# A change to a kernel

A Trainium2 kernel in raw Bass. Each change is traced through the code before it is run; then its result is given, and at the end why.

## The inputs

From the reference program:

~~~python
D_MODEL = 1024
BATCH = 1
SEQ = 256
DEPTH = 1
NSA_WIDTH = D_MODEL // 2
POOL_WIDTH = D_MODEL // 4
SGU_WIDTH = D_MODEL // 4
MIX_WIDTH = NSA_WIDTH + POOL_WIDTH + SGU_WIDTH
NSA_HEADS = 8
NSA_KV_GROUPS = 2
HEADS_PER_GROUP = NSA_HEADS // NSA_KV_GROUPS
HEAD_DIM = NSA_WIDTH // NSA_HEADS
KV_WIDTH = NSA_KV_GROUPS * HEAD_DIM
GATE_WIDTH = NSA_HEADS * 3
CMP_STRIDE = 16
CMP_LEN = 2 * CMP_STRIDE
CMP_HIDDEN = 2 * HEAD_DIM
SEL_BLOCK = 64
SEL_TOPK = 16
N_LOCAL_SEL = 2
SEL_RATIO = SEL_BLOCK // CMP_STRIDE
SEL_AGG = (1.0, 2.0, 2.0, 2.0, 1.0)
FORCE_SCORE = 1e9
WINDOW = 512
Q_BLOCK = 128
REL_BUCKETS = 32
REL_MAX_DIST = 1024
POOL_WINDOWS = (2, 4, 8, 16)
POOL_GROUPS = len(POOL_WINDOWS)
POOL_CH = POOL_WIDTH // POOL_GROUPS
SGU_GROUPS = 4
SGU_CH = SGU_WIDTH // SGU_GROUPS
SGU_CHUNK = 128
IN_WIDTHS = (NSA_WIDTH, KV_WIDTH, KV_WIDTH, KV_WIDTH, KV_WIDTH, KV_WIDTH, KV_WIDTH,
             GATE_WIDTH, POOL_WIDTH, SGU_WIDTH, SGU_WIDTH)
MEM_LEN = 256
def setup_inputs(seed=0):
    out = dict(first_inputs(seed))
    for name, value in second_inputs(seed + 1).items():
        if name != "x":
            out[name + "_2"] = value
    return out
def setup_inputs(seed=0):
    import zlib
    import numpy as np
    out = dict(_drawn_inputs(seed))
    spreads = {}
    factors = {'cmp_b1': 8.0,
     'cmp_b2': 8.0,
     'sgu_norm_b': 8.0,
     'conv_b': 6.864,
     'mlstm_head_norm_w_2': 7.432}
    for name, (base, spread) in spreads.items():
        noise = np.random.default_rng([zlib.crc32(name.encode()), seed]).standard_normal(out[name].shape)
        drawn = base * np.exp(spread * noise) if base else spread * noise
        out[name] = __import__('jax').numpy.asarray(drawn.astype(out[name].dtype))
    for name, factor in factors.items():
        out[name] = (out[name] * factor).astype(out[name].dtype)
    return out
~~~

## The kernel

This version passes the check below. Parts that the changes do not touch are left out, as marked.

~~~python
from contextlib import ExitStack
import concourse.bass as bass
from concourse import mybir
F32 = mybir.dt.float32
F32R = mybir.dt.float32r
ALU = mybir.AluOpType
ACT = mybir.ActivationFunctionType
AX = mybir.AxisListType
P = 128
S = 256
META = 16
T = META + S
D = 1024
KT = D // P
# ... lines 15 to 19 left out
E_TILES = 16
# ... lines 21 to 27 left out
EDGE, PITCH, FRAME = 48, 320, 64
X_EDGE, X_PITCH, M_EDGE = EDGE, PITCH, 16
LONG_EDGE, CONV_EDGE = 32, 16
SLOTS = 4
AHEAD = SLOTS - 1
_LAYOUT = [("kc", 1), ("vc", 1), ("vsw", 2), ("ks", 1), ("kw", 1), ("qa", 1), ("cmp", 4), ("qb", 3), ("gates", 1), ("sgu_v", 2), ("sgu_u", 2),
           ("pool", 2), ("mk", 8), ("sgu_mix", 0), ("pool_mix", 0), ("w_out", 8), ("mv", 4), ("mq", 8), ("mv2", 4),
           ("mo", 8), ("up", 44), ("down", 22), ("conv_in", 64), ("conv_out", 16), ("lgates", 1), ("lk", 8),
           ("lq", 8), ("lv", 16), ("oz", 32), ("lout", 16)]
CHUNK = {}
NCHUNKS = 0
for _name, _n in _LAYOUT:
    CHUNK[_name] = NCHUNKS
    NCHUNKS += _n
_TILES = dict(sgu_v=1, cmp=1, vsw=1, sgu_mix=1, pool_mix=2, mv=2, mv2=2, mo=2, down=2, conv_out=8, lout=2, oz=8)
TILE = {}
_t = 0
for _name, _n in _LAYOUT:
    TILE[_name] = _t
# ... lines 47 to 72 left out
L_META, L_FIRST, L_SECOND = slice(0, S), slice(S, 2 * S), slice(2 * S, L_PARTS)
# ... lines 74 to 76 left out
def span(k, w):
    return slice(k * w, (k + 1) * w) if isinstance(k, int) else bass.ds(k * w, w)
# ... lines 79 to 96 left out
def build(nc, weights, x_in, mem_in, meta_in, params, final_gain, rel_bias, onehot, out, bias_rows):
    with ExitStack() as ctx:
# ... lines 99 to 108 left out
        XH = sb("XH", [P, KT, X_PITCH], F32R)
        XL = sb("XL", [P, KT, X_PITCH], F32R)
# ... lines 111 to 114 left out
        AH = sb("AH", [P, FRAME + E_TILES * PITCH], F32R)
        AL = sb("AL", [P, FRAME + E_TILES * PITCH], F32R)
# ... lines 117 to 121 left out
        SQ = sb("SQ", [P, KT, T])
        root = sb("root", [P, T // STRIPS])
        rstd = sb("rstd", [P, T])
# ... lines 125 to 206 left out
        lq = sqv[:, 0:2048].rearrange("p (a b) -> p a b", a=KT)
# ... lines 208 to 210 left out
        VHI, VLO = [heads_of(part) for part in (XH, XL)], [heads_of(part) for part in (AH, AL)]
        mh_flat, ml_flat = MH_all[:, M_EDGE:M_EDGE + KT * S], ML_all[:, M_EDGE:M_EDGE + KT * S]
        def v_meta(h, rows=slice(0, META_ROWS)):
            return mh_flat[rows, h * L_COLS:(h + 1) * L_COLS] if h < 3 else ml_flat[rows, 0:L_COLS]
        PL = mh_flat[:, 3 * L_COLS:3 * L_COLS + S + P]
# ... lines 216 to 255 left out
        rf_zero, sum_ready, cmp_hidden, cmp_copied, rest_pool = (
            sem("rf_zero"), sem("sum_ready"), sem("cmp_hidden"), sem("cmp_copied"), sem("rest_pool"))
# ... lines 258 to 263 left out
        hi_ready, lo_ready, chunk_done = sem("hi_ready"), sem("lo_ready"), sem("chunk_done")
# ... lines 265 to 272 left out
        normed, normed_hi, normed_lo = sem("normed"), sem("normed_hi"), sem("normed_lo")
# ... lines 274 to 310 left out
        def acc(t):
            return ACC[t % 2]
        def wide_acc(name, r, w):
            return acc(TILE[name] + r)[:, 0:w] if r < 2 else SC[:, (r - 2) * 512:(r - 2) * 512 + w]
        def pool_part(r, j):
            rows = slice(r * HD, (r + 1) * HD)
            return rows, acc(TILE["pool_mix"] + r)[rows, j * S:(j + 1) * S]
        def out_acc(m):
            return (SC[:, 0:S], SC[:, 512:512 + S], OB[0][:, 0:S])[m] if m < EARLY else acc(TILE["w_out"] + m)[:, 0:S]
# ... lines 320 to 329 left out
        def freed(ins, t):
            ins.then_inc(evacuated[t % 2], 1)
# ... lines 332 to 334 left out
        def tile_cols(k, w):
            at = EDGE + k * S if w == S else CONV_EDGE + k * PITCH
            return slice(at, at + w) if isinstance(k, int) else bass.ds(at, w)
        def a_hi(k, w=S):
            return AH[:, tile_cols(k, w)]
        def a_lo(k, w=S):
            return AL[:, tile_cols(k, w)]
        def wait_rstd(eng, e):
            eng.wait_ge(rstd_ready, (NORM_X, NORM_X1, NORM_X2, NORM_H0, NORM_H1).index(e) + 1)
        def x_cols(lo):
            at = LONG_EDGE if lo == 0 else X_EDGE
            return slice(at, at + T - lo)
        def l_in(part, lo):
            return lambda k: part[:, EDGE + (8 + k) * PITCH + lo:EDGE + (8 + k) * PITCH + T]
        def l_out(part, e):
            h, v = e // 4, e % 4
            return (VHI if part is AH else VLO)[v // 2][:, h, v % 2 * S:(v % 2 + 1) * S]
        def v_cols(w):
            return slice(w * P, (w + 1) * P) if w < 2 else slice(258 + (w - 2) * P, 258 + (w - 1) * P)
# ... lines 354 to 399 left out
        def _(pool):
            chain = Chain(pool, pool_steps)
            def sum_squares(ready, lo):
                ready(0)
                for m in range(1, KT - 1):
                    ready(m)
                    ins = nc.gpsimd.tensor_tensor(SS[:, lo:T], SQ[:, 0, lo:T] if m == 1 else SS[:, lo:T], SQ[:, m, lo:T], ALU.add)
# ... lines 407 to 409 left out
            def rest(pre, lo, h, l):
                for k in range(1, KT, 2):
                    pool.wait_ge(normed_hi, 8 * pre + k + 1)
                    nc.gpsimd.tensor_tensor(l(k), SQ[:, k, lo:T], h(k).bitcast(F32), ALU.subtract).then_inc(rest_pool, 1)
# ... lines 414 to 460 left out
            with pool.Fori(0, E_TILES) as i:
                pool.wait_ge(c_conv, i + 1)
                nc.gpsimd.tensor_tensor(Yc, Yc, rstd[:, :], ALU.mult).then_inc(c_scaled, 1)
            sum_squares(lambda m: pool.wait_ge(sq_ready, SQ_H1 + m + 1), 0)
            rest(PRE_H1, 0, l_in(AH, 0), l_in(AL, 0))
# ... lines 466 to 473 left out
        def _(act):
# ... lines 475 to 493 left out
            def keep_rstd(e, w):
                act.wait_ge(rstd_spread, e + 1)
                nc.scalar.activation(rstd[:, T - w:T], spread(w), ACT.Copy).then_inc(rstd_ready, 1)
            def to_hi(pre, lo, dst, k):
                act.wait_ge(normed, k + 1)
                nc.scalar.activation(dst(k), SQ[:, k, lo:T], ACT.Copy).then_inc(normed_hi, 1)
            def to_hi_and_square(lo, u, gain, fill=None):
                for k in range(0, KT, 2):
                    for j in (k, k + 1):
                        act.wait_ge(x_updated, KT * u + j + 1)
                        nc.scalar.activation(XH[:, j, x_cols(lo)], XR[:, j, lo:T], ACT.Copy, scale=col(gain, j)).then_inc(raw_hi, 1)
# ... lines 505 to 507 left out
            def to_y(t, m, gain, n, src=None):
                src = acc(t)[:, 0:S] if src is None else src
                if m == KT // 2:
                    load_root()
                if m == KT - 1:
                    wait_chunk(act, n)
                    nc.scalar.activation(SQ[:, m, META:T], src, ACT.Square).then_inc(last_sq, 1)
                    freed(nc.scalar.activation(Y[:, m, META:T], src, ACT.Copy, scale=col(gain, m)), t)
                else:
                    wait_chunk(act, n)
                    nc.scalar.activation(Y[:, m, META:T], src, ACT.Copy, scale=col(gain, m)).then_inc(y_ready, 1)
                    freed(nc.scalar.activation(SQ[:, m, META:T], src, ACT.Square), t)
            def rows_norm(name, u, per):
                n, t = CHUNK[name], TILE[name]
                for c in range(2 * per):
                    ahead(n + c)
                    if c == per:
                        wait_chunk(act, n + per - 1)
                        for b in range(2):
                            nc.scalar.activation(sqv[:, span(b, 512)], acc(t + b)[:, :], ACT.Square,
# ... lines 528 to 540 left out
                for part in range(2):
                    last = nc.scalar.activation(y_rows[:, 1, span(part, S)], acc(t + 1)[:, span(part, S)], ACT.Copy,
# ... lines 543 to 545 left out
                freed(last, t + 1)
# ... lines 547 to 551 left out
            for k in range(KT):
                if k % 4 == 0:
                    act.wait_ge(x_loaded[k // 4], 16)
                nc.scalar.activation(XH[:, k, X_EDGE:X_EDGE + T - META], XR[:, k, META:T], ACT.Copy, scale=col("g_mix_pre", k)).then_inc(normed_hi, 1)
# ... lines 556 to 574 left out
            nc.scalar.activation(AH[:, 2048:3072], RF[:, :, :, :, :].rearrange("p a b c d -> p (a b c d)"), ACT.Copy).then_inc(rf_hi, 1)
# ... lines 576 to 613 left out
            def fill_act(h):
                if h == 0:
                    t = TILE["sgu_v"]
                    wait_chunk(act, CHUNK["sgu_v"] + 1)
                    for b in range(2):
                        last = nc.scalar.activation(vg[:, b, :], acc(t)[:, b * S:(b + 1) * S], ACT.Copy, scale=rstd_tok[:, b:b + 1])
                        if b == 0:
                            chain.note(last)
                    freed(last, t)
# ... lines 623 to 632 left out
            def keep_mem_keys(c):
                n, t = CHUNK["mk"] + c, TILE["mk"] + c
                wait_chunk(act, n)
                freed(nc.scalar.activation(KTm[:, c, :], acc(t)[:, 0:S], ACT.Copy), t)
# ... lines 637 to 684 left out
            def v_act(name, q):
# ... lines 686 to 688 left out
                freed(nc.scalar.activation(VM[:, 2 * h:2 * h + 2, :, :].rearrange("p r b c -> p b r c"),
                                           acc(t)[:, :].rearrange("p (b r c) -> p b r c", b=2, r=2), ACT.Copy), t)
# ... lines 691 to 720 left out
            def m_hi(h):
                act.wait_ge(m_outs, h + 1)
                nc.scalar.activation(AH[:, EDGE + 2 * h * S:EDGE + (2 * h + 2) * S], OB[h % 2][:, :], ACT.Copy).then_inc(act_hi, 1)
# ... lines 724 to 806 left out
            for m in range(KT):
# ... lines 808 to 811 left out
                nc.scalar.activation(XH[:, m, x_cols(0)], XR[:, m, :], ACT.Copy, scale=col("g_mlstm", m)).then_inc(raw_hi, 1)
# ... lines 813 to 817 left out
            for m in range(KT):
                ahead(CHUNK["lk"] + m)
                to_hi(PRE_H1, 0, l_in(AH, 0), m)
            for m in range(KT):
                ahead(CHUNK["lq"] + m)
# ... lines 823 to 853 left out
            for m in range(E_TILES):
                n, t = CHUNK["lv"] + m, TILE["lv"] + m
# ... lines 856 to 859 left out
                chain.note(nc.scalar.activation(lvT[:, m % 2, 0:META_ROWS].rearrange("p (a b) -> p a b", b=STRIP),
                                                acc(t)[:, 0:STRIP].unsqueeze(1).to_broadcast([P, META_ROWS // STRIP, STRIP]), ACT.Copy))
                last = nc.scalar.activation(lvT[:, m % 2, META_ROWS:META_ROWS + S], acc(t)[:, META:T], ACT.Copy)
                chain.wait()
                freed(last, t)
# ... lines 865 to 878 left out
            def l_hi(h):
                for v in range(4):
                    act.wait_ge(l_turned, 2 * h + v // 2 + 1)
                    nc.scalar.activation(l_out(AH, 4 * h + v), SC[:, v * S:(v + 1) * S], ACT.Copy,
                                         scale=col("head_norm", 4 * h + v)).then_inc(act_hi, 1)
            for h in range(LHEADS):
# ... lines 885 to 906 left out
                for q in range(2):
                    wait_chunk(act, n0 + 3)
                    act.wait_ge(l_squared, 4 * h + 4)
                    freed(nc.scalar.activation(so[:, q, :], acc(t0 + q)[:, :], ACT.Sigmoid), t0 + q)
# ... lines 911 to 915 left out
            def square_half(i):
# ... lines 917 to 920 left out
                src = acc(TILE["lout"] + i)[:, :] if i < 2 else SC[:, span(i - 2, 512)]
# ... lines 922 to 938 left out
        def _(pe):
# ... lines 940 to 983 left out
            def rows_product(n, o, x, j, b, last, first=False):
                w = n % SLOTS
                hi, lo = (p(j)[:, b * P:(b + 1) * P] for p in x)
                c = slice((j % 2) * 512, (j % 2 + 1) * 512)
# ... lines 988 to 990 left out
            def rows_stage(name, u, per, x, ready):
                t = TILE[name]
                for half in range(2):
                    o = [acc(t + b)[:, :] if half == 0 else SC[:, span(b, 512)] for b in range(2)]
                    for c in range(per):
                        n = CHUNK[name] + per * half + c
                        pe.wait_ge(lo_ready, n + 1)
                        if half == 0:
                            ready(c)
# ... lines 1000 to 1032 left out
            def side_by_side(count, n, t, o, xh, xl, u):
                for c in range(count):
                    begin(n + c, t + c, True, depth=2 if c < 2 else 4)
                for first in range(0, KT, 2):
                    for k in (first, first + 1):
                        cols = slice(k * P, (k + 1) * P)
# ... lines 1039 to 1043 left out
                    for k in (first, first + 1):
                        cols = slice(k * P, (k + 1) * P)
# ... lines 1046 to 1050 left out
            def chunk(n, t, xh, xl, w, i=0, k0=0, nk=KT, total=KT, ready=None, order=None, between=None, o=None, depth=2):
                begin(n, t, k0 == 0, i, depth)
                o = acc(t)[:, 0:w] if o is None else o
                order = order or range(k0, k0 + nk)
                for k in order:
                    j = k - k0
                    if between and j == KT // 2:
                        between()
                    if ready:
                        ready(k)
                    last = three(o, n, j, xh(k), xl(k), k0 == 0 and k == order[0], k0 + nk == total and k == order[-1])
                last.then_inc(chunk_done, 1)
            def high_first(n, t):
                s, o = n % SLOTS, acc(t)[:, 0:S]
# ... lines 1065 to 1075 left out
            def pair_tokens(n, t, xh, xl, between=None, second=None, bank=None, depth=2, high=False):
                if high:
                    pe.wait_ge(hi_ready, n + 2)
                    o = bank[:, 0:S].rearrange("p (r c) -> p r c", r=2)
                    for x in (xh, xl):
                        for k in range(KT):
                            nc.tensor.matmul(o, x(k)[:, 0:P], slots(w_hi, n, slice(k * P, (k + 1) * P)), start=(k == 0 and x is xh),
                                             stop=False)
                begin(n + 1, t, True, depth=depth)
                for b in range(2):
                    o = (acc(t) if bank is None else bank)[:, b * S:(b + 1) * S].rearrange("p (r c) -> p r c", r=2)
                    if second and b == 1:
                        second()
                    for k in range(KT):
                        if between and b == 0 and k == KT // 2:
                            between()
                        cols = slice(k * P, (k + 1) * P)
# ... lines 1093 to 1098 left out
            def xh(k):
                return XH[:, k, X_EDGE:X_EDGE + T - META]
            def xl(k):
                return XL[:, k, X_EDGE:X_EDGE + T - META]
            def xha(k):
                return XH[:, k, x_cols(0)]
            def xla(k):
                return XL[:, k, x_cols(0)]
            def x_ready(k):
                pe.wait_ge(normed_lo, k + 1)
            def h1_ready(k):
                if k % 2 == 0:
                    pe.wait_ge(normed_lo, KT + k // 2 + 1)
                else:
                    pe.wait_ge(rest_pool, k // 2 + 1)
# ... lines 1114 to 1121 left out
            chunk(CHUNK["kc"], TILE["kc"], xh, xl, S, ready=x_ready)
# ... lines 1123 to 1125 left out
            chunk(CHUNK["ks"], TILE["ks"], xh, xl, S, o=SC[:, 512:512 + S], depth=4)
            pe.wait_ge(rel_loaded, 32)
            nc.tensor.matmul(PTB[0:HEADS, 512:1024], rb[:, :], hot[0:33, :], start=True, stop=True).then_inc(bias_vec, 1)
            chunk(CHUNK["kw"], TILE["kw"], xh, xl, S, depth=4)
            chunk(*query(0), xh, xl, S, depth=4)
# ... lines 1131 to 1135 left out
            for c in range(2):
                n, t = CHUNK["cmp"] + 2 * c, TILE["cmp"]
                begin(n + 1, t, c == 0)
                o = acc(t)[0:64, 0:S].rearrange("p (r c) -> p r c", r=2)
                for k in range(KT):
                    j, cols = KT * c + k, slice(k * P, (k + 1) * P)
                    rows = slice(2048 + 64 * j, 2048 + 64 * (j + 1))
                    nc.tensor.matmul(o, AH[:, rows], slots(w_hi, n, cols), start=(j == 0), stop=False)
                    nc.tensor.matmul(o, AL[:, rows], slots(w_hi, n, cols), start=False, stop=False)
                    last = nc.tensor.matmul(o, AH[:, rows], slots(w_lo, n, cols), start=False, stop=(j == 15))
                last.then_inc(chunk_done, 2)
            pe.wait_ge(bias_copied, 1)
            chunk(*query(1), xh, xl, S, between=lambda: spread_rstd(NORM_MEM, S, spread_mem()))
# ... lines 1149 to 1152 left out
            chunk(*query(2), xh, xl, S)
# ... lines 1154 to 1163 left out
            chunk(*query(3), xh, xl, S)
            chunk(CHUNK["gates"], TILE["gates"], xh, xl, S)
# ... lines 1166 to 1178 left out
            def sgu_products():
# ... lines 1180 to 1185 left out
                for h in range(4):
                    for b in range(2):
                        o = acc(t)[(h % 2) * HD:(h % 2 + 1) * HD, (h // 2) * S + b * P:(h // 2) * S + (b + 1) * P]
                        last = nc.tensor.matmul(o, vn[:, b, h * HD:(h + 1) * HD], sw[:, h, :], start=True, stop=True)
                last.then_inc(sgu_mixed, 1)
            def pool_products():
                pe.wait_ge(pool_diff, 1)
                pw = col("pool_w", 0, 128).rearrange("p (a b) -> p a b", a=2)
                for r in range(2):
                    t = TILE["pool_mix"] + r
                    pe.wait_ge(evacuated[t % 2], t // 2)
                    for j in range(2):
                        last = nc.tensor.matmul(acc(t)[r * HD:(r + 1) * HD, j * S:(j + 1) * S], pw[r * HD:(r + 1) * HD, j, :],
                                                pd[r * HD:(r + 1) * HD, j, :], start=True, stop=True)
                last.then_inc(pool_mixed, 1)
            def qk(h):
# ... lines 1202 to 1210 left out
                for b in range(2):
                    for c in range(2):
                        rows = slice(c * HD, (c + 1) * HD)
# ... lines 1214 to 1251 left out
            for h in range(HEADS):
# ... lines 1253 to 1255 left out
                elif h < HEADS - 1:
# ... lines 1257 to 1268 left out
                    chunk(CHUNK[name] + c, TILE[name] + c, *x, S)
                    pv(h - 1)
                    chunk(CHUNK[name] + c + 1, TILE[name] + c + 1, *x, S)
# ... lines 1272 to 1298 left out
            for m in range(EARLY, KT):
                chunk(CHUNK["w_out"] + m, TILE["w_out"] + m, a_hi, a_lo, S, depth=2 * (m - EARLY) + 4 if m < EARLY + 2 else 2)
# ... lines 1301 to 1311 left out
                    for j in range(2):
                        last = nc.tensor.matmul(SC[:, (h % 2) * 512 + b * S:(h % 2) * 512 + (b + 1) * S],
                                                qM[:, 2 * h + j, b * P:(b + 1) * P], KTm[:, 2 * h + j, :],
                                                start=(j == 0), stop=(j == 1))
                last.then_inc(m_scores, 1)
            def m_turn(h):
                pe.wait_ge(m_probs, h + 1)
                if h >= 2:
                    pe.wait_ge(m_copied, h - 1)
                for m in range(2):
                    for b in range(2):
                        last = nc.tensor.transpose(PTB[:, (h % 2) * 512 + m * S + b * P:(h % 2) * 512 + m * S + (b + 1) * P],
                                                   Em[:, h % 2, b, m * P:(m + 1) * P], ident[:, :])
                last.then_inc(m_turned, 1)
            def m_pv(h):
                pe.wait_ge(m_copied, h + 1)
                t = TILE[("mv", "mv2")[h // 2]] + h % 2
                wait_evacuated(pe, t)
                if h >= 2:
                    pe.wait_ge(act_lo, ACT_MEM + h - 1)
                for v in range(2):
                    for m in range(2):
                        last = nc.tensor.matmul(OB[h % 2][:, v * S:(v + 1) * S], VM[:, 2 * h + v, m, :], PTm[:, h % 2, m, :],
                                                start=(m == 0), stop=(m == 1))
                last.then_inc(m_outs, 1)
            stat_x(NORM_X1, 1, S)
            for m in range(KT):
                chunk(CHUNK["mq"] + m, TILE["mq"] + m, xh, xl, S, ready=raw_ready(RAW_X1) if m == 0 else None)
                if m == 0:
                    spread_rstd(NORM_X1, S)
                if m == 2:
                    m_qk(0)
                if m == 4:
                    m_qk(1)
                if m == 5:
                    m_turn(0)
                if m == 6:
                    m_qk(2)
                    m_pv(0)
                if m == 7:
                    m_turn(1)
            m_qk(3)
            pair_tokens(CHUNK["mv2"], TILE["mv2"], mem_h, mem_l)
            m_pv(1)
            m_turn(2)
            pair_tokens(CHUNK["mv2"] + 2, TILE["mv2"] + 1, mem_h, mem_l)
            m_turn(3)
            m_pv(2)
            m_pv(3)
            rows_stage("mo", 0, 4, (a_hi, a_lo), lambda c: pe.wait_ge(act_lo, ACT_MEM + c + 1))
            def ffn_pe(i, r, between=None):
                chunk(CHUNK["up"] + r, TILE["up"] + r, xh, xl, S, i=i, o=up_acc(r), depth=4, between=between)
            side_by_side(3, CHUNK["up"], TILE["up"], up_acc, xh, xl, RAW_X2)
            stat_x(NORM_X2, 2, S)
            ffn_pe(0, 3, lambda: spread_rstd(NORM_X2, S))
            keep_warm(1, PTB)
            with pe.Fori(1, FFN_TILES // 2) as i:
                for r in range(4):
                    ffn_pe(i, r)
            rows_stage("down", 1, FFN_TILES // 2, (ffn_hi, ffn_lo), lambda c: pe.wait_ge(act_lo, ACT_FFN + 2 * c + 2))
            def conv_pe(i, r, between=None):
                chunk(CHUNK["conv_in"] + r, TILE["conv_in"] + r, xha, xla, T, i=i, o=conv_acc(r), depth=4, between=between)
            side_by_side(3, CHUNK["conv_in"], TILE["conv_in"], conv_acc, xha, xla, RAW_H0)
            stat_x(NORM_H0, 3, T)
            conv_pe(0, 3, lambda: spread_rstd(NORM_H0, T))
            with pe.Fori(1, E_TILES) as i:
                for r in range(4):
                    conv_pe(i, r)
            for m in range(KT):
                for c in range(2):
                    chunk(CHUNK["conv_out"] + 2 * m + c, TILE["conv_out"] + m, lambda k: a_hi(k, T), lambda k: a_lo(k, T), T,
                          k0=8 * c, total=E_TILES, ready=(lambda k: pe.wait_ge(act_lo, ACT_CONV + k + 1)) if m == 0 else None)
            chunk(CHUNK["lgates"], TILE["lgates"], xha, xla, T, ready=raw_ready(RAW_H1))
# ... lines 1385 to 1392 stand in the diff
                    for b in range(2):
                        nc.tensor.transpose(OB[0][:, 4 * b:4 * b + 4], gA[0:LHEADS, META + b * P:META + (b + 1) * P], unit)
                    for a in range(0, META_ROWS, STRIP):
                        nc.tensor.matmul(OB[0][a:a + STRIP, 8:12], gA[0:LHEADS, 0:STRIP], unit, start=True, stop=True)
                    for b in range(2):
                        last = nc.tensor.transpose(OB[0][:, 12 + 4 * b:16 + 4 * b], negFM[:, META + b * P:META + (b + 1) * P], unit)
                    last.then_inc(g_turned, 1)
            def l_qk(h):
                if h == 0:
                    pe.wait_ge(g_split, 1)
                    wait_evacuated(pe, TILE["lk"] + 7)
                    wait_evacuated(pe, TILE["lq"] + 7)
                elif h >= 2:
                    pe.wait_ge(act_lo, ACT_LSTM + 4 * (h - 1))
                nc.tensor.matmul(SC[:, 640:640 + S], selr[:, h, :], rows_hl, start=True, stop=True)
                for j in range(2):
                    nc.tensor.matmul(SC[:, 0:S], lk[:, 2 * h + j, META:META + P], lq[:, 2 * h + j, :], start=(j == 0), stop=(j == 1))
                for j in range(2):
                    for a in range(0, META_ROWS, STRIP):
                        nc.tensor.matmul(SC[a:a + STRIP, S:2 * S], lk[:, 2 * h + j, 0:STRIP], lq[:, 2 * h + j, :],
                                         start=(j == 0), stop=(j == 1))
                for j in range(2):
                    last = nc.tensor.matmul(SC[:, 512:512 + P], lk[:, 2 * h + j, META + P:T], lq[:, 2 * h + j, P:S],
                                            start=(j == 0), stop=(j == 1))
                last.then_inc(l_scores, 1)
            def l_pv(h):
                pe.wait_ge(l_probs, 2 * h + 2)
                for q in (1, 0):
                    if h:
                        if q:
                            pe.wait_ge(l_scaled, 4 * h)
                        else:
                            pe.wait_ge(z_freed, 2 * h)
                    cols = slice(q * P, (q + 1) * P)
                    products = [(PH[0:META_ROWS, L_META][:, cols], v_meta(h))]
                    for b in range(q + 1):
                        c = cols if b == 0 else slice(S, S + P)
                        hi, lo = PH[:, S:L_PARTS][:, c], PL[:, c]
                        products += [(hi, VHI[b][:, h, :]), (hi, VLO[b][:, h, :]), (lo, VHI[b][:, h, :])]
                    for i, (p, v) in enumerate(products):
                        for half in range(2):
                            v_part = v[:, 0:258] if half == 0 else v[:, 258:L_COLS]
                            last = nc.tensor.matmul(num_acc(q, half), p, v_part, start=(i == 0), stop=(i == len(products) - 1))
                    last.then_inc(l_num, 1)
            def l_turn(h):
                for v in range(4):
                    for q in range(2):
                        if v == 0:
                            pe.wait_ge(l_gated, 2 * h + q + 1)
                        last = nc.tensor.transpose(SC[:, v * S + q * P:v * S + (q + 1) * P], G[:, q, v * P:(v + 1) * P], ident[:, :])
                    if v % 2:
                        last.then_inc(l_turned, 1)
            def v_turn(m):
                wait_evacuated(pe, TILE["lv"] + m)
                if m >= 2:
                    pe.wait_ge(l_vcopied, m - 1)
                if m == 0:
                    pe.wait_ge(g_cols, 1)
                o = OB[m % 2]
                for b in range(2):
# ... lines 1453 to 1459 stand in the diff
                    l_qk(0)
            def rows_chunk(n, c, o, t=None):
                pe.wait_ge(lo_ready, n + 1)
                x = l_in(AH, META), l_in(AL, META)
                for b in range(2):
                    if t is not None:
                        pe.wait_ge(evacuated[(t + b) % 2], (t + b) // 2)
                    for j in (2 * c, 2 * c + 1):
                        last = rows_product(n, o[b], x, j, b, j == KT - 1, j == 0)
                last.then_inc(chunk_done, 1)
            for h in range(LHEADS):
                n, t = CHUNK["oz"] + 8 * h, TILE["oz"] + 2 * h
                o = [acc(t)[:, :], acc(t + 1)[:, :]]
                for c in range(4):
                    rows_chunk(n + c, c, o, t if c == 0 else None)
                    if h == 0 and c == 0:
                        v_turn(E_TILES - 1)
                    if h == 0 and c == 1:
                        pe.wait_ge(l_vcopied, E_TILES)
                        l_pv(h)
                    if h and c == 0:
                        l_pv(h)
                        l_turn(h - 1)
                    if c == 2 and h + 1 < LHEADS:
                        l_qk(h + 1)
                pe.wait_ge(l_scaled, 4 * h + 2)
                for c in range(4):
                    rows_chunk(n + 4 + c, c, [OB[0][:, :], OB[1][:, :]])
            x = (lambda k: l_out(AH, k)), (lambda k: l_out(AL, k))
            t = TILE["lout"]
            for half in range(2):
                o = [acc(t + b)[:, :] if half == 0 else SC[:, span(b, 512)] for b in range(2)]
                for b in range(2):
                    if half == 0:
                        pe.wait_ge(evacuated[(t + b) % 2], (t + b) // 2)
                    for f in range(4):
                        nc.tensor.matmul(o[b][:, f * P:(f + 1) * P], XR[:, 4 * half + f, META + b * P:META + (b + 1) * P], ident[:, :],
                                         is_transpose=True, start=(f == 0), stop=False)
                for group in ([c] for c in range(8)) if half == 0 else ([0], [1], [2], [3], [4, 5, 6, 7]):
                    for b in range(2):
                        for c in group:
                            n = CHUNK["lout"] + 8 * half + c
                            if b == 0:
                                pe.wait_ge(lo_ready, n + 1)
                            if b == 0 and half == 0:
                                pe.wait_ge(act_lo, ACT_LSTM + 2 * c + 2)
                            for j in (2 * c, 2 * c + 1):
                                last = rows_product(n, o[b], x, j, b, j == 15)
                            if b:
                                last.then_inc(chunk_done, 1)
                            elif c == 7:
                                last.then_inc(half_done, 1)
                    if half == 0 and group == [1]:
                        l_turn(LHEADS - 1)
        @block.vector
        def _(dve):
            chain = Chain(dve, vec_steps)
            V = nc.vector
            def lo(n, i=0):
                dve.wait_ge(hi_ready, n + 1 + 4 * i)
                s = n % SLOTS
                V.tensor_tensor(w_lo[:, s, :], raw[:, s, :], w_hi[:, s, :].bitcast(F32), ALU.subtract).then_inc(lo_ready, 1)
            def ahead(n, i=0):
                if n + AHEAD < NCHUNKS:
                    lo(n + AHEAD, i)
            def invert_root(e, w):
                dve.wait_ge(root_ready, e + 1)
                V.reciprocal(root[:, 0:w // STRIPS], root[:, 0:w // STRIPS]).then_inc(inverted, 1)
            def wait_spread(e):
                dve.wait_ge(rstd_spread, e + 1)
            def apply_norm(pre, gain, a, r, h, l, k):
                if k < KT:
                    V.scalar_tensor_tensor(out=SQ[:, k, a:T], in0=XR[:, k, a:T], scalar=col(gain, k), in1=r,
                                           op0=ALU.mult, op1=ALU.mult).then_inc(normed, 1)
                k -= 2
                if k >= 0 and (pre == PRE_X or k % 2 == 0):
                    dve.wait_ge(normed_hi, 8 * pre + k + 1)
                    V.tensor_tensor(l(k), SQ[:, k, a:T], h(k).bitcast(F32), ALU.subtract).then_inc(normed_lo, 1)
            def raw_rest(u, gain, a, k):
                dve.wait_ge(raw_hi, 8 * u + k + 1)
                V.scalar_tensor_tensor(out=XL[:, k, x_cols(a)], in0=XR[:, k, a:T], scalar=col(gain, k),
                                       in1=XH[:, k, x_cols(a)].bitcast(F32), op0=ALU.mult, op1=ALU.subtract).then_inc(raw_lo, 1)
# ... lines 1542 to 1579 left out
            def rows_update(name, u, update, post, pre, a):
                t = TILE[name]
                for b in range(2):
# ... lines 1583 to 1586 left out
                    if b == 0:
                        freed(V.tensor_scalar(y_rows[:, 0, 0:512], acc(t)[:, :], rstd_b, None, ALU.mult), t)
# ... lines 1589 to 1604 left out
            for k in range(KT):
                dve.wait_ge(normed_hi, k + 1)
                V.scalar_tensor_tensor(out=XL[:, k, X_EDGE:X_EDGE + T - META], in0=XR[:, k, META:T], scalar=col("g_mix_pre", k),
                                       in1=XH[:, k, X_EDGE:X_EDGE + T - META].bitcast(F32), op0=ALU.mult, op1=ALU.subtract).then_inc(normed_lo, 1)
# ... lines 1609 to 1614 left out
            for v, name in enumerate(("kc", "vc")):
                n, t = CHUNK[name], TILE[name]
                wait_chunk(dve, n)
                for g in range(GROUPS):
                    rows = slice(g * HD, (g + 1) * HD)
                    last = V.tensor_tensor(KC2[0:HD, v, g, :], acc(t)[rows, 0:S], rstd[rows, META:T], ALU.mult)
                    if g == 0:
                        chain.note(last)
                freed(last, t)
# ... lines 1624 to 1629 left out
            for v in range(2):
                dve.wait_ge(shifted, 2 * v + 2)
                for g in range(GROUPS):
                    src = KC2[:, v, g, :].rearrange("p (c l) -> p l c", l=CSTRIDE)
                    for half in range(2):
                        ks = slice(8 * half, 8 * half + 8)
# ... lines 1636 to 1643 left out
            V.tensor_tensor(AL[:, 2048:3072], rf, AH[:, 2048:3072].bitcast(F32), ALU.subtract).then_inc(cmp_in, 1)
            lo(8)
            def keep_keys(j, name, src):
                wait_chunk(dve, CHUNK[name])
                freed(V.tensor_tensor(kT[:, j, :], src[:, 0:S], rstd[:, META:T], ALU.mult), TILE[name])
# ... lines 1649 to 1655 left out
            freed(last, TILE["vsw"])
            keep_keys(0, "ks", SC[:, 512:1024])
            keep_keys(1, "kw", acc(TILE["kw"]))
            lo(9)
            lo(10)
            def keep_query(j):
                n, t = query(j)
                wait_chunk(dve, n)
                freed(V.scalar_tensor_tensor(out=qT[:, j, :], in0=acc(t)[:, 0:S], scalar=HD ** -0.5, in1=rstd[:, META:T],
# ... lines 1665 to 1671 left out
            freed(V.tensor_copy(ch[0:64, :], acc(t)[0:64, 0:S]), t)
# ... lines 1673 to 1688 left out
            for g in range(GROUPS):
                rows = slice(g * HD, (g + 1) * HD)
# ... lines 1691 to 1707 left out
            freed(V.tensor_tensor(gT[0:24, :], acc(t)[0:24, 0:S], rstd[0:24, META:T], ALU.mult), t)
# ... lines 1709 to 1781 left out
            def fill_late(h):
                if h == 1:
                    for j in range(2):
                        n, t = CHUNK["sgu_u"] + j, TILE["sgu_u"] + j
                        wait_chunk(dve, n)
                        freed(V.tensor_tensor(uT[:, j, :], acc(t)[:, 0:S], rstd[:, META:T], ALU.mult), t)
                    dve.wait_ge(mem_hi, 1)
                    V.tensor_tensor(ML[:, :, :], mem_raw, MH[:, :, :].bitcast(F32), ALU.subtract).then_inc(mem_lo, 1)
                if h == 2:
                    for j in range(2):
# ... lines 1792 to 1795 left out
                        freed(V.tensor_tensor(pT[:, j, META:T], acc(t)[:, 0:S], rstd[:, META:T], ALU.mult), t)
                if h == HEADS - 1:
                    t = TILE["sgu_mix"]
                    dve.wait_ge(sgu_mixed, 1)
                    freed(V.tensor_tensor(vg[:, :, :].rearrange("p j (n t) -> p j n t", n=2),
                                          acc(t)[:, :].rearrange("p (j n t) -> p j n t", j=2, n=2),
# ... lines 1802 to 1806 left out
            for h in range(HEADS):
# ... lines 1808 to 1811 left out
                two = slice(h - h % 2, h - h % 2 + 2)
# ... lines 1813 to 1847 left out
            for r in range(2):
# ... lines 1849 to 1853 left out
                freed(last, TILE["pool_mix"] + r)
# ... lines 1855 to 1874 left out
            def m_lo(h):
                dve.wait_ge(act_hi, ACT_MEM + h + 1)
                V.tensor_tensor(AL[:, EDGE + 2 * h * S:EDGE + (2 * h + 2) * S], OB[h % 2][:, :], AH[:, EDGE + 2 * h * S:EDGE + (2 * h + 2) * S].bitcast(F32),
                                ALU.subtract).then_inc(act_lo, 1)
            for m in range(KT):
                n, t = CHUNK["mq"] + m, TILE["mq"] + m
                wait_chunk(dve, n)
                freed(V.scalar_tensor_tensor(out=qM[:, m, :], in0=acc(t)[:, 0:S], scalar=(D // MEM_HEADS) ** -0.5, in1=rstd[:, META:T],
# ... lines 1883 to 1907 left out
            def ffn_dve(p, i, first=False, second=False, third=False):
                for v in range(2):
# ... lines 1910 to 1913 left out
                    freed(V.tensor_tensor(Ut[:, v, :], up_acc((2 * p + v) % 4), rstd[:, META:T], ALU.mult), t)
# ... lines 1915 to 1939 left out
            chain.end_rounds(8, 4)
            for p in range(17, FFN_TILES):
                ffn_dve(p, 0)
            ffn_taps(FFN_TILES - 1, 1, 0)
            rows_ahead("down", 1, FFN_TILES // 2)
            rows_update("down", 1, 2, "g_ffn_post", "g_conv", 0)
            ahead(CHUNK["conv_in"])
            invert_root(NORM_H0, T)
            ahead(CHUNK["conv_in"] + 1)
            wait_rstd(dve, NORM_H0)
            V.tensor_tensor(rstd2, rstd[:, :], rstd[:, :], ALU.mult).then_inc(squared_rstd, 1)
            ctaps = col("conv_taps", 0, 48).rearrange("p (a b) -> p a b", b=3)
            chain.link(V.memset(CX[:, 0:2], 0.0))
            base_hi = ACT_CONV
            def conv_dve(i, first=False, second=False):
                n, t = CHUNK["conv_in"], TILE["conv_in"]
                wait_chunk(dve, n, i)
                freed(V.tensor_tensor(cT, conv_acc(0), rstd2, ALU.mult), t)
                if not first and not second:
                    ahead(n, i)
                wait_chunk(dve, n + 1, i)
                wait_evacuated(dve, t, i)
                freed(V.tensor_tensor(CX[:, 2:T + 2], conv_acc(1), cT, ALU.mult), t + 1)
                if first:
                    ahead(n + 2, i)
                    ahead(n + 3, i)
                wait_evacuated(dve, t + 1, i)
                chain.link(V.tensor_scalar(Yc, CX[:, 2:T + 2], ctaps[:, span(i, 1), 2], None, ALU.mult))
                chain.link(V.scalar_tensor_tensor(out=Yc, in0=CX[:, 1:T + 1], scalar=ctaps[:, span(i, 1), 1], in1=Yc, op0=ALU.mult, op1=ALU.add))
                V.scalar_tensor_tensor(out=Yc, in0=CX[:, 0:T], scalar=ctaps[:, span(i, 1), 0], in1=Yc, op0=ALU.mult, op1=ALU.add).then_inc(c_conv, 1)
                if not first:
                    ahead(n + 1, i)
                wait_chunk(dve, n + 2, i)
                freed(V.tensor_tensor(ZZ, conv_acc(2), rstd[:, :], ALU.mult), t + 2)
                ahead(n + (4 if first else 2), i)
                dve.wait_ge(c_sig, 1 + i)
                chain.link(V.tensor_tensor(ZZ, ZZ, SZ, ALU.mult))
                dve.wait_ge(c_scaled, 1 + i)
                chain.link(V.tensor_tensor(Yc, Yc, ZZ, ALU.mult))
                wait_chunk(dve, n + 3, i)
                freed(V.tensor_tensor(Fc, conv_acc(3), Yc, ALU.mult), t + 3)
                if not first:
                    ahead(n + 3, i)
                dve.wait_ge(act_hi, base_hi + 1 + i)
                V.tensor_tensor(a_lo(i, T), Fc, a_hi(i, T).bitcast(F32), ALU.subtract).then_inc(act_lo, 1)
            dve.wait_ge(squared_rstd, 1)
            conv_dve(0, first=True)
            conv_dve(1, second=True)
            chain.count -= 8
            with dve.Fori(2, E_TILES) as i:
                chain.begin_round(i, 4)
                conv_dve(i)
            chain.end_rounds(E_TILES, 4)
            for m in range(KT):
                n, t = CHUNK["conv_out"] + 2 * m, TILE["conv_out"] + m
                ahead(n)
                wait_chunk(dve, n + 1)
                freed(V.tensor_tensor(XR[:, m, :], acc(t)[:, 0:T], XR[:, m, :], ALU.add), t)
                ahead(n + 1)
                raw_rest(RAW_H1, "g_mlstm", 0, m)
            invert_root(NORM_H1, T)
            wait_rstd(dve, NORM_H1)
            def lk_tiles(first, end):
                for m in range(first, end):
                    n, t = CHUNK["lk"] + m, TILE["lk"] + m
                    wait_chunk(dve, n)
                    freed(V.tensor_tensor(lk[:, m, :], acc(t)[:, 0:T], rstd[:, :], ALU.mult), t)
                    apply_norm(PRE_H1, "g_mlstm", 0, rstd[:, :], l_in(AH, 0), l_in(AL, 0), m + 1)
                    ahead(n)
            n, t = CHUNK["lgates"], TILE["lgates"]
            wait_chunk(dve, n)
            freed(V.tensor_tensor(gx[0:36, :], acc(t)[0:36, 0:T], rstd[0:36, :], ALU.mult), t)
            ahead(n)
            apply_norm(PRE_H1, "g_mlstm", 0, rstd[:, :], l_in(AH, 0), l_in(AL, 0), 0)
# ... lines 2014 to 2021 stand in the diff
                    chain.note(V.tensor_copy(selr, sel[:, :, :]))
                    chain.note(V.memset(rows_hl.bitcast(F32), 0.0))
                    chain.note(V.memset(absent[0:META_ROWS, :], MASKED))
                    chain.wait()
                    for a in range(0, META_ROWS, STRIP):
                        chain.note(V.memset(absent[a:a + META, :], 0.0))
                if m == 2:
                    chain.note(V.memset(gone[0:LHEADS, :], 1.0))
                    dve.wait_ge(g_raw, 1)
                    chain.note(V.tensor_scalar(lf[32:36, :], gx[32:36, :], 0.0, None, ALU.min))
                    chain.wait()
                    dve.wait_ge(g_ln, 1)
                    chain.link(V.tensor_tensor(lf[0:LHEADS, :], lf[32:36, :], gl[32:36, :], ALU.subtract))
                if m == 3:
                    chain.link(V.tensor_tensor_scan(gF[0:LHEADS, :], gone[0:LHEADS, :], lf[0:LHEADS, :], 0.0, ALU.mult, ALU.add))
                    V.tensor_tensor(gA[0:LHEADS, :], gx[0:LHEADS, :], gF[0:LHEADS, :], ALU.subtract).then_inc(g_rows, 1)
                    dve.wait_ge(g_rows, 1)
                    chain.link(V.tensor_tensor_scan(gM[0:LHEADS, :], gone[0:LHEADS, :], gA[0:LHEADS, :], 0.0, ALU.mult, ALU.max))
                if m == 4:
                    V.tensor_scalar(negM, gM[0:LHEADS, :], -1.0, None, ALU.mult).then_inc(g_rows, 1)
                    dve.wait_ge(g_rows, 2)
                    V.tensor_tensor(negFM, negM, gF[0:LHEADS, :], ALU.subtract).then_inc(g_rows, 1)
                    chain.link(V.tensor_copy(rows_hl[0:LHEADS, :], negM[:, META:T]))
                    V.tensor_tensor(rows_hl[STRIP:STRIP + LHEADS, :], negM[:, META:T], rows_hl[0:LHEADS, :].bitcast(F32),
                                    ALU.subtract).then_inc(g_split, 1)
                if m == 7:
                    dve.wait_ge(g_turned, 1)
                    chain.note(V.tensor_scalar(acol[0:META_ROWS, 2, :], OB[0][0:META_ROWS, 8:12], absent[0:META_ROWS, :], None, ALU.add))
                    chain.note(V.tensor_copy(em, OB[0][:, 12:20]))
                    last = V.tensor_copy(acol[:, 0:2, :], OB[0][:, 0:8].rearrange("p (a b) -> p a b", a=2))
                    chain.wait()
                    last.then_inc(g_cols, 1)
            def l_weights(h):
                dve.wait_ge(l_scores, h + 1)
                dve.wait_ge(l_decay, 3 * h + 3)
                if h:
                    dve.wait_ge(l_phi, 2 * h)
                V.tensor_tensor(PF[0:META_ROWS, L_META], SC[0:META_ROWS, S:2 * S], Dl[0:META_ROWS, L_META], ALU.mult).then_inc(l_weighted, 1)
                dve.wait_ge(l_masked, 2 * h + 2)
                V.tensor_tensor(PF[:, L_FIRST], SC[:, 0:S], Dl[:, L_FIRST], ALU.mult).then_inc(l_weighted, 1)
                V.tensor_tensor(PF[:, L_SECOND], SC[:, 512:512 + P], Dl[:, L_SECOND], ALU.mult).then_inc(l_weighted, 1)
            def probs_lo(h):
                dve.wait_ge(l_phi, 2 * h + 2)
                lows = slice(2 * STRIP, META_ROWS)
                V.tensor_tensor(PL, PF[:, S:L_PARTS], PH[:, S:L_PARTS].bitcast(F32), ALU.subtract).then_inc(l_probs, 1)
                V.tensor_tensor(PH[lows, L_META], PF[lows, L_META], PH[lows, L_META].bitcast(F32), ALU.subtract).then_inc(l_probs, 1)
            def v_lo(m):
                dve.wait_ge(l_vhi, 3 * m + 3)
                o, c = OB[m % 2], v_cols(m % 4)
                lows = slice(STRIP, 2 * STRIP)
                for b in range(2):
                    chain.note(V.tensor_tensor(VLO[b][:, m // 4, c], o[:, b * P:(b + 1) * P], VHI[b][:, m // 4, c].bitcast(F32), ALU.subtract))
                last = V.tensor_tensor(v_meta(m // 4, lows)[:, c], o[lows, 2 * P:3 * P], v_meta(m // 4, lows)[:, c].bitcast(F32), ALU.subtract)
                chain.wait()
                last.then_inc(l_vcopied, 1)
            for m in range(E_TILES):
                ahead(CHUNK["lv"] + m)
                if m == 0:
                    for b in range(2):
                        for part, value in ((VHI[b], 1.0), (VLO[b], 0.0)):
                            chain.note(V.memset(part[:, :, S:S + 1].bitcast(F32), value))
                            chain.note(V.memset(part[:, :, S + 1:S + 2].bitcast(F32), 0.0))
                    for h in range(LHEADS):
                        for k, value in enumerate((1.0, 0.0, 1.0)):
                            chain.note(V.memset(v_meta(h, slice(k * STRIP, (k + 1) * STRIP))[:, S:S + 1].bitcast(F32), value))
                        chain.note(V.memset(v_meta(h)[:, S + 1:S + 2].bitcast(F32), 0.0))
                if m >= 2:
                    v_lo(m - 2)
                if m == 8:
                    l_weights(0)
                if m == 12:
                    probs_lo(0)
            v_lo(E_TILES - 2)
# ... lines 2095 to 2103 left out
            def l_lo(h):
                for v in range(4):
                    e = 4 * h + v
                    dve.wait_ge(act_hi, base_hi + 4 * h + 2 * (v // 2) + 2)
                    V.scalar_tensor_tensor(out=l_out(AL, e), in0=SC[:, v * S:(v + 1) * S], scalar=col("head_norm", e),
                                           in1=l_out(AH, e).bitcast(F32), op0=ALU.mult, op1=ALU.subtract).then_inc(act_lo, 1)
# ... lines 2110 to 2160 left out
            for c in range(16):
# ... lines 2162 to 2164 left out
                if c == 10:
# ... lines 2166 to 2168 left out
                    for b in range(2):
                        last = V.tensor_tensor(scaled[:, b, :], acc(TILE["lout"] + b)[:, :], final_row[:, 0:512], ALU.mult)
# ... lines 2171 to 2183 left out
def _pack_weights(np, a):
# ... lines 2185 to 2221 left out
    lq, lk, lv, lo, lz, lg = np.split(a["mlstm_in_w_2"][0], [1024, 2048, 4096, 6144, 8192], axis=1)
    parts += [narrow(lg, np.concatenate([ar(4), ar(32, 36)]))] + lin(lk) + lin(lq) + lin(lv)
# ... lines 2224 to 2297 left out
~~~

## The check

Each version is built for the chip and then run in the instruction-level simulator with its race detector on. The run must end, and the outputs must be finite and agree with the reference within bounds. A version can fail by a data race, a semaphore race, a deadlock, NaN or inf, wrong values, a read of memory that it has not written, or a refusal by the build. The simulator fills memory that was never written with NaN and refuses most reads of bytes that still belong to an earlier tile. The race detector takes semaphore waits and drains, with what follows from them, as order. Queue order serves between TensorE's matmuls and transposes, except in the row-tile case below; on another engine it does not order a compute instruction's write after an earlier compute instruction's read, whatever the distance. It also counts as data races, when nothing orders them, two engines on one PSUM bank and 32-partition quadrant, reads included; two matmuls from different row tiles of one tiling mode into one bank and quadrant; and two Pool instructions in which different Q7 cores both read or both write the same 16 partitions, the cores being counted from each operand's start partition. A wait on an engine's compute instruction covers its earlier compute instructions. Most reads of SBUF or PSUM bytes last written under another tensor's name are refused, padding included.

## Change 1, to the kernel above

~~~diff
--- before.py
+++ after.py
@@ -1385,8 +1385,9 @@
             stat_sum(NORM_H1, 2, lambda: pe.wait_ge(sq_ready, SQ_H1 + KT), T)
             for m in range(KT):
                 chunk(CHUNK["lk"] + m, TILE["lk"] + m, xha, xla, T, between=(lambda: spread_rstd(NORM_H1, T)) if m == 0 else None)
+            x_tokens = slice(LONG_EDGE + META, LONG_EDGE + T)
             for m in range(KT):
-                chunk(CHUNK["lq"] + m, TILE["lq"] + m, l_in(AH, META), l_in(AL, META), S, ready=h1_ready if m == 0 else None)
+                chunk(CHUNK["lq"] + m, TILE["lq"] + m, lambda k: XH[:, k, x_tokens], lambda k: XL[:, k, x_tokens], S)
                 if m == 6:
                     pe.wait_ge(g_rows, 3)
                     unit = ident[0:LHEADS, 0:LHEADS]
@@ -1453,7 +1454,7 @@
                     nc.tensor.transpose(o[:, b * P:(b + 1) * P], lvT[:, m % 2, META_ROWS + b * P:META_ROWS + (b + 1) * P], ident[:, :])
                 nc.tensor.transpose(o[0:META_ROWS, 2 * P:3 * P], lvT[:, m % 2, 0:META_ROWS], ident[:, :]).then_inc(l_vturned, 1)
             for m in range(E_TILES):
-                chunk(CHUNK["lv"] + m, TILE["lv"] + m, l_in(AH, 0), l_in(AL, 0), T)
+                chunk(CHUNK["lv"] + m, TILE["lv"] + m, l_in(AH, 0), l_in(AL, 0), T, ready=h1_ready if m == 0 else None)
                 if m >= 1:
                     v_turn(m - 1)
                 if m == 4:
@@ -2014,8 +2015,12 @@
             lk_tiles(0, KT)
             for m in range(KT):
                 n, t = CHUNK["lq"] + m, TILE["lq"] + m
+                if m == 0:
+                    dve.wait_ge(normed_hi, 2 * KT)
+                    dve.wait_ge(rest_pool, KT // 2)
                 wait_chunk(dve, n)
-                freed(V.tensor_scalar(lq[:, m, :], acc(t)[:, 0:S], S ** -0.5, None, ALU.mult), t)
+                freed(V.scalar_tensor_tensor(out=lq[:, m, :], in0=acc(t)[:, 0:S], scalar=S ** -0.5, in1=rstd[:, META:T],
+                                             op0=ALU.mult, op1=ALU.mult), t)
                 ahead(n)
                 if m == 1:
                     dve.wait_ge(consts_ready, 7)
~~~

### Trace

1. Hunks in diff order.
   - PE, `lq` loop: adds `x_tokens = slice(48, 304)`. The moving operands change from `l_in(AH/AL, META)` to `XH/XL[:, k, 48:304]`, and `ready=h1_ready` goes.
   - PE, `lv` loop: `h1_ready` is added at m == 0.
   - DVE, `lq` loop: at m == 0 adds waits `normed_hi >= 16` and `rest_pool >= 4`. The evacuation becomes `scalar_tensor_tensor` with `in1=rstd[:, META:T]`.

2. Does XH/XL hold the right numbers? `x_cols(0)` starts at LONG_EDGE = 32 and spans 32:304. `nc.scalar.activation(XH[:, m, x_cols(0)], XR[:, m, :], ... scale=col("g_mlstm", m))` and `raw_rest(RAW_H1, "g_mlstm", 0, m)` fill XH and XL with gain times XR over all 272 columns. Token META sits at 32 + 16 = 48, so 48:304 is 256 tokens, equal to S. The old operand was gain times XR times rstd, and rstd is per token, so it commutes past the contraction. The evacuation applies S ** -0.5 and `rstd[:, META:T]`, which is 256 wide. The value is the same apart from rounding.

3. Are those bytes ready without a `ready`? `chunk(CHUNK["lgates"], ..., ready=raw_ready(RAW_H1))` precedes on PE, and the `lk` chunks already read the same XH/XL spans. Ready.

4. Is XH/XL overwritten too early? `VHI` is `heads_of` XH and XL. The DVE `lv` loop at m == 0 memsets VHI's columns S and S+1. Before that, the DVE `lq` loop at m = 7 ran `wait_chunk(dve, n)` for lq7, whose matmuls and all earlier ones are complete by then. ScalarE's VHI copies follow `l_vturned`, and v_turn(0) is issued after lv1. That write-after-read is ordered by `wait_chunk`.

5. `lq` is `sqv[:, 0:2048]`; with the added waits it is taken as a view of SQ. SQ[:, k] covers 272k to 272k+272; lq[:, m] covers 256m to 256m+256. Readers of what `apply_norm` writes into SQ are:
   - ScalarE `to_hi`: 8 increments of `normed_hi` at the start and 8 here, so 16 means all are done.
   - Pool `rest`: k = 1, 3, 5, 7, so 4 increments, and 4 means all are done.
   - DVE's own subtracts for even k, which queue order does not protect.

6. Is the DVE self-hazard open? The k = 6 subtract is issued in `lk_tiles` m = 7 through `apply_norm(..., 8)` and reads 1632:1904. It is overlapped by lq6 (1536:1792) and lq7 (1792:2048). lq6 waits for chunk lq6, which waits `lo_ready` for lq6; that `lo` is issued by `ahead(lq3)`, after the subtract. Covered.
   k = 4 reads 1088:1360, met by lq4 and lq5. It is issued at lk m = 5, and `lo(lq4)` comes from `ahead(lq1)`, later. k = 2 reads 544:816, met by lq2 and lq3; it is issued at lk m = 3, before lo(lq2) from `ahead(lk7)`. k = 0 reads 0:272, met by lq0 and lq1; it is issued at lk m = 1, and lo(lq0) comes from `ahead(lk5)`. Each is closed through `lo_ready` and the chunk wait. DVE's SQ writes are covered through `normed` and then `normed_hi`.

7. Can the new waits hang? `to_hi(7)` needs `normed` 8, produced by `apply_norm` with k = 7 in lk m = 6. Pool's k = 7 needs `normed_hi` 16. Neither waits for an lq evacuation. ScalarE's `ahead(lk7)` prepares lq2, whose slot was last used by lk6, which DVE has already seen done. No cycle. Each semaphore has one incrementing engine and the target is its final value.

8. lv's `h1_ready`: even k waits `normed_lo` 9 to 12, and odd k waits `rest_pool` 1 to 4. The default order visits k = 0..7 before each matmul, so every AH/AL slice is gated, with the hi half implied by the subtract's own `normed_hi` wait. The later oz reads follow on PE.

9. Operand legality: `acc(t)` is the only PSUM input and `rstd` is in SBUF. The Trainium skill allows VectorE one PSUM tensor input; both start at partition 0. The accumulator banks and `freed` counts are unchanged.

10. Is rstd alive through lq7? No printed write to `rstd` follows the NORM_H1 `keep_rstd`. The homes of `gone`, `selr`, `rows_hl` and `lvT` are left out, so an alias with rstd or XH/XL cannot be excluded.

11. Weighing: the riskiest new access is DVE's lq write over SQ once the PE-side gate is gone. It is closed by `dve.wait_ge(normed_hi, 2 * KT)`, `dve.wait_ge(rest_pool, KT // 2)` and the `lo_ready` chain. XH/XL reuse is closed by lq7's `wait_chunk`. The printed lines show no fault; the forecast is a pass, with unseen aliases as the remaining risk.

Verdict before the run: it passes the check (chance of passing: 83 in 100).

### Result

The version passed the check. It also gave the right result on a Trainium2 chip.

## Why change 1 passed

A near version failed with a data race:

~~~text
RaceCondition: Single-core race (core 0)
WRITE(SQ) without proper synchronization with prior op READ(SQ) which is Pool instruction #100, but this WRITE is only synchronized with Pool instructions through #99.
Prior Instruction I-310 :  PL TensorTensor wait:S[normed_hi]>=10 out=[dt.float32r@AL_set+2928:[[5184, 128], [1, 272]]] in=[dt.float32@SQ_set+272:[[2176, 128], [1, 272]], dt.float32@AH_set+2928:[[5184, 128], [1, 272]]] op=AluOpType.subtract  update:S[rest_pool]++1
[cut]
~~~

From that version to this one:

~~~diff
--- before.py
+++ after.py
@@ -2016,4 +2016,7 @@
             for m in range(KT):
                 n, t = CHUNK["lq"] + m, TILE["lq"] + m
+                if m == 0:
+                    dve.wait_ge(normed_hi, 2 * KT)
+                    dve.wait_ge(rest_pool, KT // 2)
                 wait_chunk(dve, n)
                 freed(V.scalar_tensor_tensor(out=lq[:, m, :], in0=acc(t)[:, 0:S], scalar=S ** -0.5, in1=rstd[:, META:T],
~~~

The riskiest spot is DVE's write of `lq`, which is `sqv[:, 0:2048]` and shares memory with SQ. Pool's `rest` reads `SQ[:, k, lo:T]` for odd k. Earlier, `ready=h1_ready` on the first `lq` chunk held PE until `rest_pool` reached 4, so DVE's `wait_chunk` for lq0 carried that order. The change feeds `lq` from XH/XL and moves `h1_ready` to `lv`, so lq can finish with Pool still reading SQ.

`dve.wait_ge(rest_pool, KT // 2)` replaces the order: `rest` increments once each for k = 1, 3, 5, 7. The near version differs only by lacking the two DVE waits. Its message names I-310, a Pool subtract reading `SQ_set+272` (k = 1, elements 272:544) on `normed_hi>=10`. The write is not identified; likely it is lq1 (256:512), since lq0 ends at 256.

The rule is in the check's text: waits and drains, with what follows from them, give order. Pool's k = 7 itself waits for `normed_hi` 16, so the `rest_pool` wait also covers ScalarE's SQ reads; the separate `normed_hi` wait is not shown to be needed. DVE's own even-k subtracts are ordered through `lo_ready` and the chunk waits.

The arithmetic holds because rstd is per token and is applied at evacuation.

The trace in hindsight. The forecast was right. Step 5 decided it: it set Pool's odd-k reads against `lq` and counted 4 increments; the near run's I-310 is one of those reads. Recounts of the SQ ranges, the `ahead` offsets and `normed_lo` 9 to 12 agree with the code.

Step 5 took `sqv` as a view of SQ from the added waits, since its definition is not printed; the message's WRITE(SQ) supports it. Step 3 leaned on the unprinted body of `raw_ready`, and step 7 on ScalarE's unprinted `ahead`. The pass settles both for the checked run, along with step 10's doubt about aliases of rstd, XH and XL. The chip result confirms the values there separately; the near version on a chip is not run.

To carry over. When a matmul's operands change and its ready-wait moves later, check whether that wait also ordered the evacuation's write into reused memory after another engine's reads, and look for a wait on the writing engine that restores it.
